# A change to a kernel

A Trainium2 kernel in Tile. Each change is traced through the code before it is run; then its result is given, and at the end why.

## The inputs

From the reference program:

~~~python
D_MODEL = 1024
BATCH = 1
SEQ = 256
DEPTH = 2
GRID_W = 64
CTX_LEN = 256
EPS = 1e-6
N_MOD = 9
MIX_W = D_MODEL
POOL_W = MIX_W // 4
GLA_W = MIX_W // 4
ATT_W = MIX_W // 4
FNET_W = MIX_W - POOL_W - GLA_W - ATT_W
POOL_WINDOWS = (2, 4, 8, 16)
POOL_GW = POOL_W // len(POOL_WINDOWS)
GLA_HEADS = 4
GLA_DV = GLA_W // GLA_HEADS
GLA_DK = GLA_DV // 2
GLA_RANK = 16
GLA_TAU = 16.0
GLA_CHUNK = 64
ATT_HD = 64
ATT_QH = ATT_W // ATT_HD
ATT_KVH = 2
ATT_GROUP = ATT_QH // ATT_KVH
ROPE_FREQS = ATT_HD // 4
ROPE_THETA = 10000.0
Q_BLOCK = 128
FNET_HEADS = 4
FNET_HD = FNET_W // FNET_HEADS
D_FF = 2816
PROJ_SIZES = (POOL_W,
              GLA_HEADS * GLA_DK, GLA_HEADS * GLA_DK, GLA_W, GLA_RANK, GLA_RANK, GLA_W,
              ATT_QH * ATT_HD, ATT_KVH * ATT_HD, ATT_KVH * ATT_HD,
              FNET_W)
D_IN = sum(PROJ_SIZES)
kernel_name = 'hybrid_parallel_group_diffusion_block'
_drawn_inputs = setup_inputs
def setup_inputs(seed: int = 0) -> dict:
    key = jax.random.key(seed)
    ks = jax.random.split(key, 24)
    f32 = jnp.float32
    L, D = DEPTH, D_MODEL
    def nrm(k, shape, s):
        return jax.random.normal(k, shape, f32) * s
    return {
        'x': nrm(ks[0], (BATCH, SEQ, D), 1.0),
        'c': nrm(ks[1], (BATCH, D), 1.0),
        'ctx': nrm(ks[2], (BATCH, CTX_LEN, D), 1.0),
        'c_ctx': nrm(ks[3], (D,), 1.0),
        'w_mod': nrm(ks[4], (L, D, N_MOD * D), 0.5 * D ** -0.5),
        'b_mod': nrm(ks[5], (L, N_MOD * D), 0.01),
        'norm_g': 1.0 + nrm(ks[6], (L, 3, D), 0.02),
        'ffn_wg': nrm(ks[7], (L, 2, D, D_FF), D ** -0.5),
        'ffn_wu': nrm(ks[8], (L, 2, D, D_FF), D ** -0.5),
        'ffn_wd': nrm(ks[9], (L, 2, D_FF, D), D_FF ** -0.5),
        'w_in': nrm(ks[10], (L, D, D_IN), D ** -0.5),
        'w_out': nrm(ks[11], (L, MIX_W, D), MIX_W ** -0.5),
        'pool_w': nrm(ks[12], (L, len(POOL_WINDOWS), POOL_GW, POOL_GW), POOL_GW ** -0.5),
        'pool_scale': 1.0 + nrm(ks[13], (L, POOL_W), 0.1),
        'gla_wa': nrm(ks[14], (L, 2, GLA_RANK, GLA_HEADS * GLA_DK), GLA_RANK ** -0.5),
        'gla_ba': nrm(ks[15], (L, 2, GLA_HEADS * GLA_DK), 0.1),
        'gla_norm': 1.0 + nrm(ks[16], (L, GLA_DV), 0.02),
        'att_qnorm': 1.0 + nrm(ks[17], (L, ATT_HD), 0.02),
        'att_knorm': 1.0 + nrm(ks[18], (L, ATT_HD), 0.02),
        'fnet_w': nrm(ks[19], (L, FNET_W, FNET_W), FNET_W ** -0.5),
        'final_norm': 1.0 + nrm(ks[20], (D,), 0.02),
    }
def setup_inputs(seed=0):
    import zlib
    import numpy as np
    out = dict(_drawn_inputs(seed))
    spreads = {}
    factors = {'b_mod': 4.073,
     'norm_g': 5.725,
     'pool_scale': 2.929,
     'gla_ba': 8.0,
     'gla_norm': 8.0,
     'att_qnorm': 8.0,
     'att_knorm': 8.0,
     'final_norm': 2.955}
    for name, (base, spread) in spreads.items():
        noise = np.random.default_rng([zlib.crc32(name.encode()), seed]).standard_normal(out[name].shape)
        drawn = base * np.exp(spread * noise) if base else spread * noise
        out[name] = __import__('jax').numpy.asarray(drawn.astype(out[name].dtype))
    for name, factor in factors.items():
        out[name] = (out[name] * factor).astype(out[name].dtype)
    return out
~~~

## The kernel

This version passes the check below. Parts that the changes do not touch are left out, as marked.

~~~python
from contextlib import ExitStack
import numpy as np
import concourse.bass as bass
import concourse.tile as tile
from concourse import mybir
from concourse._compat import with_exitstack
F32 = mybir.dt.float32
F32R = mybir.dt.float32r
U8 = mybir.dt.uint8
AF = mybir.ActivationFunctionType
ALU = mybir.AluOpType
AX = mybir.AxisListType
PSUM = bass.MemoryType.PSUM
P = 128
D = 1024
KB = D // P
NL = 256
T = 512
EPS = 1e-6
DFF = 2816
PARTS = ((0, 8), (8, 8), (16, 6))
LEVELS = (64, 32, 16, 8, 4, 2, 1)
CONST_COLS = (("trif", 128), ("trib", 128), ("strf", 128), ("strb", 128), ("hm", 256))
MIXC = sum(n for _, n in CONST_COLS)
def constants():
# ... lines 26 to 48 left out
    an = 2 * np.pi * ((n[:, None] * n[None, :]) % NL) / NL
    sc = 1.0 / np.sqrt(256.0 * 64.0)
    dn = np.concatenate([np.cos(an) * sc, np.sin(an) * sc], axis=1)
    dn = dn.reshape(2, P, 512).transpose(1, 0, 2).reshape(P, 1024)
    m = np.arange(64)
# ... lines 54 to 73 left out
def backbone_kernel(ctx: ExitStack, tc: tile.TileContext, a: dict, out: bass.AP):
    nc = tc.nc
    V, A, TE, SY = nc.vector, nc.scalar, nc.tensor, nc.sync
    cpool = ctx.enter_context(tc.tile_pool(name="cpool", bufs=1))
    wpool = ctx.enter_context(tc.tile_pool(name="wpool", bufs=3))
    npool = ctx.enter_context(tc.tile_pool(name="npool", bufs=1))
    ps = ctx.enter_context(tc.tile_pool(name="ps", bufs=4, space=PSUM))
    uid = [0]
    def nm(s):
        uid[0] += 1
        return f"{s}_{uid[0]}"
    def bank(tag="mm", lab="b"):
        bufs = {"mm": 5, "aux": 3}[tag]
        return ps.tile([P, 512], F32, tag=tag, name=nm(lab), bufs=bufs)
    base = cpool.tile([P, 6 * P], F32, name="base")
    SY.dma_start(base, a["k_base"])
    ident = base[:, 0:P]
    sel = base[:, P:5 * P].rearrange("p (c q) -> p c q", c=4)
    ones = base[:, 5 * P:6 * P]
    mhalf = cpool.tile([P, 8], F32, name="mhalf")
    V.memset(mhalf, -0.5)
    oneb = cpool.tile([P, 1], F32, name="oneb")
    V.memset(oneb, 1.0)
    xT = cpool.tile([P, KB, T], F32, name="xT")
    modT = [cpool.tile([P, 9, KB, 2], F32, name=f"modT{l}") for l in range(2)]
    gsc = [cpool.tile([P, 3, KB, 2], F32, name=f"gsc{l}") for l in range(2)]
    gate = [cpool.tile([P, 2, KB, 2], F32, name=f"gate{l}") for l in range(2)]
    scc = cpool.tile([P, KB, 2], F32, name="scc")
    vt = [cpool.tile([P, P], F32, name=f"vt{i}") for i in range(2)]
    with tc.tile_pool(name="start", bufs=1) as sp:
        vrow = [sp.tile([P, P], F32, name=f"vrow{l}") for l in range(2)]
# ... lines 105 to 107 left out
        SY.dma_start(vrow[0][72:96, :], a["norm_g"][0].rearrange("g (r q) -> (g r) q", q=P))
        SY.dma_start(vrow[0][96:104, :], a["c"].rearrange("o (r q) -> (o r) q", q=P))
        SY.dma_start(vrow[0][104:112, :], a["c_ctx"].rearrange("(r q) -> r q", q=P))
        SY.dma_start(vrow[0][112:120, :], a["final_norm"].rearrange("(r q) -> r q", q=P))
        SY.dma_start(vrow[1][0:72, :], a["b_mod"][1].rearrange("(r q) -> r q", q=P))
        SY.dma_start(vrow[1][72:96, :], a["norm_g"][1].rearrange("g (r q) -> (g r) q", q=P))
        SY.dma_start(vrow[1][96:100, :], a["pool_scale"].rearrange("l (r q) -> (l r) q", q=P))
        for l in range(2):
            pt = bank("aux", lab="pt")
            TE.transpose(pt[:, 0:P], vrow[l], ident)
            V.tensor_copy(vt[l], pt[:, 0:P])
        A.activation(scc, vt[0][:, 96:112].rearrange("p (v k) -> p k v", v=2), AF.Silu)
        for s, nmx in ((0, "x"), (1, "ctx")):
            for t in range(2):
                xr = sp.tile([P, D], F32, tag="xr", name=nm("xr"), bufs=4)
                SY.dma_start(xr, a[nmx][0, t * P:(t + 1) * P, :])
                for hf in range(2):
                    pt = bank("aux", lab="pt")
                    for k in range(4):
                        TE.transpose(pt[:, k * P:(k + 1) * P], xr[:, (4 * hf + k) * P:(4 * hf + k + 1) * P], ident)
                    c0 = s * NL + t * P
                    V.tensor_copy(xT[:, 4 * hf:4 * hf + 4, c0:c0 + P],
                                  pt.rearrange("p (k q) -> p k q", k=4))
        pm = [bank("mm") for _ in range(4)]
        for kb in range(KB):
            wm = sp.tile([P, 2048], F32, tag="wm", name=nm("wm"), bufs=3)
            SY.dma_start(wm, a["w_mod"][0, kb * P:(kb + 1) * P, 0:2048])
            for j in range(4):
                TE.matmul(pm[j][0:2, :], scc[:, kb, :], wm[:, j * 512:(j + 1) * 512],
                          start=(kb == 0), stop=(kb == KB - 1))
        mrow = sp.tile([2, 2048], F32, name="mrow")
        for j in range(4):
            A.copy(mrow[:, j * 512:(j + 1) * 512], pm[j][0:2, :])
        pt = bank("aux", lab="pt")
        for j in range(16):
            TE.transpose(pt[:, 2 * j:2 * j + 2], mrow[:, j * P:(j + 1) * P], ident[0:2, 0:2])
        V.tensor_tensor(modT[0][:, 0:2].rearrange("p m k v -> p (m k) v"),
                        pt[:, 0:32].rearrange("p (j v) -> p j v", v=2),
                        vt[0][:, 0:16, None].broadcast_to((P, 16, 2)), ALU.add)
    xtra = []
    turn = {"raw": 0, "hi": 0}
    def pick(tag, nb, nx):
        turn[tag] += 1
        if xtra and turn[tag] % (nb + nx) >= nb:
            return dict(pool=xtra[-1], tag="x" + tag, bufs=nx)
        return dict(pool=wpool, tag=tag, bufs=nb)
    def wload(src, n):
        k = pick("raw", 2, 2)
        raw = k.pop("pool").tile([P, 8, 256], F32, name=nm("raw"), **k)
        SY.dma_start(raw[:, 0:n, 0:src.shape[1]], src.rearrange("(k p) c -> p k c", p=P))
        return raw
    def wtiles():
        k = pick("hi", 3, 2)
        pool, tag = k.pop("pool"), k.pop("tag")
        return (pool.tile([P, 8, P], F32R, tag=tag, name=nm("hi"), **k),
                pool.tile([P, 8, P], F32R, tag=tag + "l", name=nm("lo"), **k))
    def wsplit(raw, n, c0):
        hi, lo = wtiles()
        A.copy(hi[:, 0:n, :], raw[:, 0:n, c0:c0 + P])
        V.tensor_tensor(lo[:, 0:n, :], raw[:, 0:n, c0:c0 + P], hi[:, 0:n, :].bitcast(F32), ALU.subtract)
        return hi, lo
    def mm3(o, whl, ahl, kbs, n, tok0=0, first=True, last=True, k0=0):
        wh, wl = whl
        ah, al = ahl
        for q, kb in enumerate(kbs):
            st = first and q == 0
            sp_ = last and q == len(kbs) - 1
            mh = ah[:, k0 + kb, tok0:tok0 + n]
            TE.matmul(o, wh[:, kb, :], mh, start=st, stop=False)
            TE.matmul(o, wh[:, kb, :], al[:, k0 + kb, tok0:tok0 + n], start=False, stop=False)
            TE.matmul(o, wl[:, kb, :], mh, start=False, stop=sp_)
    def mod_finish(l, m0, m1, nv=2):
        for m in range(m0, m1):
            if m in (1, 4, 7):
                g = m // 3
                V.scalar_tensor_tensor(gsc[l][:, g, :, 0:nv], modT[l][:, m, :, 0:nv], 1.0,
                                       vt[l][:, 72 + 8 * g:80 + 8 * g, None].broadcast_to((P, KB, nv)),
                                       op0=ALU.add, op1=ALU.mult)
            if m in (2, 8):
                V.tensor_scalar_mul(gate[l][:, m // 6, :, 0:nv], modT[l][:, m, :, 0:nv], 0.5)
    mod_finish(0, 0, 2)
    class Mods:
        def __init__(self, pool, l, m0, m1):
            self.pool, self.l, self.m0, self.m1 = pool, l, m0, m1
            self.red = pool.tile([P, 9, 2, 32], F32, tag=f"red{m0}", name=nm("red"))
            self.steps = self._steps()
        def nvec(self, m):
            return 1 if self.l == 1 and m >= 5 else 2
        def _steps(self):
            l = self.l
            for m in range(self.m0, self.m1):
                nv = self.nvec(m)
                acc = [self.pool.tile([P, D], F32, tag=f"acc{v}", name=nm("acc")) for v in range(nv)]
                for kb in range(KB):
                    wm = self.pool.tile([P, D], F32, tag="wmb", name=nm("wmb"), bufs=2)
                    SY.dma_start(wm, a["w_mod"][l, kb * P:(kb + 1) * P, m * D:(m + 1) * D])
                    for v in range(nv):
                        if kb == 0:
                            V.tensor_scalar_mul(acc[v], wm, scc[:, kb, v:v + 1])
                        else:
                            V.scalar_tensor_tensor(acc[v], wm, scc[:, kb, v:v + 1], acc[v],
                                                   op0=ALU.mult, op1=ALU.add)
                    if kb < KB - 1:
                        yield
                for v in range(nv):
                    tr = self.pool.tile([P, D], F32, tag="tr", name=nm("tr"))
                    V.transpose(tr, acc[v])
                    V.tensor_reduce(self.red[:, m, v, :], tr.rearrange("p (b j) -> p b j", j=32),
                                    axis=AX.X, op=ALU.add)
                yield
            groups = [(self.m0, self.m1, self.nvec(self.m0))]
            for g0, g1, nv in groups:
                pt = bank("aux", lab="pt")
                n = (g1 - g0) * nv * KB
                for m in range(g0, g1):
                    for c in range(4):
                        o = (m - g0) * nv * KB
                        TE.matmul(pt[:, o:o + nv * KB],
                                  sel[:, c, :],
                                  self.red[:, m, 0:nv].rearrange("p v (k c) -> p v k c", c=4)[:, :, :, c],
                                  start=(c == 0), stop=(c == 3))
                V.tensor_tensor(modT[l][:, g0:g1, :, 0:nv],
                                pt[:, 0:n].rearrange("p (m v k) -> p m k v", v=nv, k=KB),
                                vt[l][:, g0 * KB:g1 * KB].rearrange("p (m k) -> p m k", k=KB)[:, :, :, None]
                                .broadcast_to((P, g1 - g0, KB, nv)), ALU.add)
                mod_finish(l, g0, g1, nv)
            yield
        def run(self, n=1):
            for _ in range(n):
                if next(self.steps, "end") == "end":
                    return False
            return True
    def rsqrt(out, ps, tmp, scale):
        n = out.shape[-1]
        V.tensor_scalar(tmp, ps, scale, EPS, op0=ALU.mult, op1=ALU.add)
        nc.gpsimd.tensor_tensor(out, tmp, mhalf[:, 0:n], ALU.pow)
    class Stats:
        def __init__(self, S):
            self.S, self.n = S, len(S) * NL
            self.acc = npool.tile([P, T], F32, tag="ssacc", name=nm("ssacc"))
            self.sq = None
            self.pb = {}
            self.rr = {}
        def add(self, kb, s=None):
            c = slice(0, self.n) if s is None else slice(s * NL, (s + 1) * NL)
            if kb == 0:
                A.activation(self.acc[:, c], xT[:, kb, c], AF.Square)
                return
            if kb < KB - 1:
                sq = npool.tile([P, T], F32, tag="sq", name=nm("sq"))
                A.activation(sq[:, c], xT[:, kb, c], AF.Square)
                V.tensor_tensor(self.acc[:, c], self.acc[:, c], sq[:, c], ALU.add)
                return
            if self.sq is None:
                self.sq = npool.tile([P, T], F32, tag="sqz", name=nm("sqz"))
            A.activation(self.sq[:, c], xT[:, kb, c], AF.Square)
        def fin(self, s, bc=True):
            pt = bank("aux", lab="ss")
            for k in range(2):
                c = slice((2 * s + k) * P, (2 * s + k + 1) * P)
                TE.matmul(pt[:, k:k + 1], self.acc[:, c], ones[:, 0:1], start=True, stop=False)
                TE.matmul(pt[:, k:k + 1], self.sq[:, c], ones[:, 0:1], start=False, stop=True)
            ms = npool.tile([P, 2], F32, tag="ms", name=nm("ms"), bufs=2)
            rr = npool.tile([P, 2], F32, tag="rr", name=nm("rr"), bufs=2)
            rsqrt(rr, pt[:, 0:2], ms, 1.0 / D)
            self.rr[s] = rr
            if not bc:
                return
            dg = npool.tile([P, 2, P], F32, tag="dg", name=nm("dg"))
            for k in range(2):
                V.tensor_scalar_mul(dg[:, k, :], ident, rr[:, k:k + 1])
            pb = bank("aux", lab="pb")
            TE.matmul(pb[:, 0:NL], ones, dg.rearrange("p t q -> p (t q)"), start=True, stop=True)
            self.pb[s] = pb
    def adaln(st, l, g, msh):
        xh = npool.tile([P, KB, T], F32R, tag="xh", name=nm("xh"))
        xl = npool.tile([P, KB, T], F32R, tag="xl", name=nm("xl"))
        for s in st.S:
            c = slice(s * NL, (s + 1) * NL)
            for kb in range(KB):
                tt = npool.tile([P, NL], F32, tag="tt", name=nm("tt"), bufs=3)
                V.scalar_tensor_tensor(tt, xT[:, kb, c], gsc[l][:, g, kb, s:s + 1], st.pb[s][:, 0:NL],
                                       op0=ALU.mult, op1=ALU.mult)
                sh = modT[l][:, msh, kb, s:s + 1]
                A.activation(xh[:, kb, c], tt, AF.Identity, bias=sh)
                V.scalar_tensor_tensor(xl[:, kb, c], tt, sh, xh[:, kb, c].bitcast(F32),
                                       op0=ALU.add, op1=ALU.subtract)
        return xh, xl
    def residual(o, m, gt, s):
        c = slice(s * NL, (s + 1) * NL)
        V.scalar_tensor_tensor(xT[:, m, c], o[:, c], gt[:, m, s:s + 1], xT[:, m, c], op0=ALU.mult, op1=ALU.add)
    def down(m_raw, nk, order, yhl, gt, S, new, bg=()):
        n = len(S) * NL
        for mp in range(0, KB, 2):
            rd = m_raw(mp)
            if mp < KB - 2 or new is None:
                for j in range(2):
                    m = mp + j
                    po = bank(lab="po")
                    mm3(po[:, 0:n], wsplit(rd, nk, j * P), yhl, order, n)
                    for s in S:
                        residual(po, m, gt, s)
                    if new is not None:
                        new.add(m)
                    for f in bg:
                        f()
                continue
            ws = [wsplit(rd, nk, j * P) for j in range(2)]
            pos = [bank(lab="po") for j in range(2)]
            for s in S:
                for j in range(2):
                    mm3(pos[j][:, s * NL:(s + 1) * NL], ws[j], yhl, order, NL, tok0=s * NL)
                    residual(pos[j], mp + j, gt, s)
                    new.add(mp + j, s)
                new.fin(s, bc=new.bc)
    def group(outs, ahl, S):
        ah, al = ahl
        for s in S:
            c = slice(s * NL, (s + 1) * NL)
            for kb in range(KB):
                for o, (wh, wl) in outs:
                    TE.matmul(o[:, c], wh[:, kb, :], ah[:, kb, c], start=(kb == 0), stop=False)
                    TE.matmul(o[:, c], wh[:, kb, :], al[:, kb, c], start=False, stop=False)
                    TE.matmul(o[:, c], wl[:, kb, :], ah[:, kb, c], start=False, stop=(kb == KB - 1))
    def half_ffn(l, i, S, st, mods_at=None, last=False):
# ... lines 333 to 335 left out
        with tc.tile_pool(name=nm("ffn"), bufs=2) as fp, tc.tile_pool(name=nm("mods"), bufs=1) as mp_:
            xtra.append(fp)
            bga, bgb, flush = mods_at(mp_) if mods_at else ((), (), lambda: None)
            for f0, nf in PARTS:
                hh = fp.tile([P, 8, T], F32R, tag="hh", name=nm("hh"), bufs=1)
                hl = fp.tile([P, 8, T], F32R, tag="hl", name=nm("hl"), bufs=1)
                for fb in range(0, nf, 2):
                    cs = slice((f0 + fb) * P, (f0 + fb + 2) * P)
                    rg = wload(a["ffn_wg"][l, i][:, cs], KB)
                    ru = wload(a["ffn_wu"][l, i][:, cs], KB)
                    first = f0 + fb == 0
                    if first:
                        pre = [(bank(lab=x), wsplit(r, KB, c)) for x, r, c in (("pg", rg, 0), ("pu", ru, 0), ("pg", rg, P))]
                        group(pre, xhl, S)
                    for j in range(2):
                        f = fb + j
                        if first and j == 0:
                            pg, pu = pre[0][0], pre[1][0]
                        else:
                            if first:
                                pg = pre[2][0]
                            else:
                                pg = bank(lab="pg")
                                mm3(pg[:, 0:n], wsplit(rg, KB, j * P), xhl, range(KB), n)
                            pu = bank(lab="pu")
                            mm3(pu[:, 0:n], wsplit(ru, KB, j * P), xhl, range(KB), n)
                        sg = fp.tile([P, T], F32, tag="sg", name=nm("sg"))
                        hf = fp.tile([P, T], F32, tag="hf", name=nm("hf"))
                        A.activation(sg[:, 0:n], pg[:, 0:n], AF.Silu)
                        V.tensor_tensor(hf[:, 0:n], pu[:, 0:n], sg[:, 0:n], ALU.mult)
                        A.copy(hh[:, f, 0:n], hf[:, 0:n])
                        V.tensor_tensor(hl[:, f, 0:n], hf[:, 0:n], hh[:, f, 0:n].bitcast(F32), ALU.subtract)
                        for b in bga:
# ... lines 369 to 372 left out
                def rdn(mp):
                    return wload(a["ffn_wd"][l, i][f0 * P:(f0 + nf) * P, mp * P:(mp + 2) * P], nf)
# ... lines 375 to 379 left out
    def mixer(l, st):
        co = l == 0
        NQ = T if co else NL
        S = (0, 1) if co else (0,)
        TL = (0, 1, 2, 3) if co else (0, 1)
        NT = len(TL)
# ... lines 386 to 388 left out
        def pool_(name):
            return ms.enter_context(tc.tile_pool(name=nm(name), bufs=1))
        gp, ap_, fp, pp = pool_("gp"), pool_("att"), pool_("fnet"), pool_("pool")
        mix = gp.tile([P, MIXC], F32, name=nm("mix"))
# ... lines 393 to 397 left out
        lm = gp.tile([P, len(LEVELS) * P], U8, name=nm("lm"))
        lf = gp.tile([P, 2, T], F32, tag="E", name=nm("lf"), bufs=2)
# ... lines 400 to 402 left out
        rows = gp.tile([P, 3, 64], F32, name=nm("rows"))
        for k, nme in enumerate(("gla_norm", "att_qnorm", "att_knorm")):
            SY.dma_start(rows[:, k, :], a[nme][l][None, :].broadcast_to((P, 64)))
        rT = gp.tile([33, T], F32, tag="E", name=nm("rT"), bufs=2)
        waug = gp.tile([33, 256], F32, name=nm("waug"))
# ... lines 408 to 412 left out
        def proj_fm(raw, c0, dst_cb, n=T):
            o = bank(lab="pfm")
            mm3(o[:, 0:n], wsplit(raw, KB, c0), xhl, range(KB), n)
            dst_cb(o)
        def proj_tm(raw, dst_cb, tiles):
# ... lines 418 to 436 left out
        qk = gp.tile([P, 2, T], F32, name=nm("qk"))
        q_, k_ = qk[:, 0], qk[:, 1]
        raw_r = wload(wi[:, 768:896], KB)
        raw_qk = wload(wi[:, 256:512], KB)
        pre = [(bank(lab="pfm"), wsplit(r, KB, c)) for r, c in ((raw_r, 0), (raw_qk, 0), (raw_qk, P))]
        group(pre, xhl, (0, 1))
        A.copy(rT[0:32, :], pre[0][0][0:32, :])
        A.mul(q_[:, 0:NQ], pre[1][0][:, 0:NQ], 32.0 ** -0.5)
        A.copy(k_, pre[2][0])
        gt = []
        for t2 in range(2):
            pz = bank(lab="pz")
            for k in range(2):
                t = 2 * t2 + k
                TE.matmul(pz[:, k * 256:k * 256 + 256], rT[:, t * P:(t + 1) * P], waug, start=True, stop=True)
            e = gp.tile([P, 2, 256], F32, tag="AT", name=nm("e"), bufs=4)
            ef = e.rearrange("p t c -> p (t c)")
            A.activation(ef, pz, AF.Abs)
            A.activation(ef, ef, AF.Exp, scale=-1.0)
            A.activation(ef, ef, AF.Ln, bias=oneb)
            V.scalar_tensor_tensor(ef, pz, 0.0, ef, op0=ALU.min, op1=ALU.subtract)
            gt.append(e)
        def gtile(t, d):
            return gt[t // 2][:, t % 2, d * P:(d + 1) * P]
        bfb = gp.tile([P, 2, T], F32, name=nm("bfb"))
        for d, tri in ((0, cm["trif"]), (1, cm["trib"])):
            pb = bank(lab="pbt")
            for t in range(4):
                TE.matmul(pb[:, t * P:(t + 1) * P], gtile(t, d), tri, start=True, stop=True)
            A.copy(bfb[:, d], pb)
        bf, bb = bfb[:, 0], bfb[:, 1]
        raw = wload(wi[:, 512:768], KB)
        v_ = gp.tile([P, 4, 256], F32, name=nm("v"))
        proj_tm(raw, lambda t, o: A.copy(v_[:, t, :], o[:, 0:256]), range(4))
        dec = gp.tile([P, 2, 4], F32, name=nm("dec"))
        A.activation(dec[:, 0], bf.rearrange("p (t c) -> p t c", c=P)[:, :, P - 1], AF.Exp, scale=1.0 / 16)
        A.activation(dec[:, 1], bb.rearrange("p (t c) -> p t c", c=P)[:, :, 0], AF.Exp, scale=1.0 / 16)
        pk = bank(lab="pk")
        for t in range(4):
            TE.transpose(pk[:, t * P:(t + 1) * P], k_[:, t * P:(t + 1) * P], ident)
        ktm = gp.tile([P, 4, P], F32, tag="og", name=nm("ktm"))
        A.copy(ktm.rearrange("p t c -> p (t c)"), pk)
        ORD = ((2, 3, 0), (3, 2, 1))
        Sst = [[None] * 3 for _ in range(2)]
        def states(d):
            psf = bank(lab="psf")
            for k, t in enumerate(ORD[d]):
                TE.matmul(psf[:, k * P:(k + 1) * P], cm["strf" if d == 0 else "strb"], gtile(t, d),
                          start=True, stop=True)
            kx = gp.tile([P, 3, P], F32, tag="kx", name=nm("kx"), bufs=2)
            A.activation(kx.rearrange("p t c -> p (t c)"), psf[:, 0:3 * P], AF.Exp, scale=1.0 / 16)
            for k, t in enumerate(ORD[d]):
                V.tensor_tensor(kx[:, k], kx[:, k], ktm[:, t], ALU.mult)
            for k, t in enumerate(ORD[d]):
                pu = bank(lab="pus")
                TE.matmul(pu[:, 0:256], kx[:, k], v_[:, t, :], start=True, stop=True)
                sn = gp.tile([P, 256], F32, tag=f"S{d}{k}", name=nm("S"))
                V.tensor_tensor(sn, pu[:, 0:256], cm["hm"], ALU.mult)
                if k:
                    V.scalar_tensor_tensor(sn, Sst[d][k - 1], dec[:, d, t:t + 1], sn, op0=ALU.mult, op1=ALU.add)
                Sst[d][k] = sn
        rope = ap_.tile([P, 2, 2, 64], F32, name=nm("rope"))
        SY.dma_start(rope.rearrange("p a t d -> p (a t d)"), a["k_rope"])
        vK = ap_.tile([P, 4, P], F32, name=nm("vK"))
        xqk = ap_.tile([P, 4, 6, 64], F32, name=nm("xqk"))
        qkT = ap_.tile([P, 3, T], F32, name=nm("qkT"))
        msq = ap_.tile([P, 4, 2, 6], F32, name=nm("msq"))
        def prep(t, o, h0, nh):
            x = xqk[:, t, h0:h0 + nh]
            ov = o[:, 0:nh * 64].rearrange("p (h d) -> p h d", d=64)
            sq = ap_.tile([P, 4, 64], F32, tag="t1", name=nm("sq"), bufs=2)[:, 0:nh]
            if h0 == 0:
                A.copy(x.rearrange("p (b g) d -> p g b d", b=2), ov.rearrange("p (g b) d -> p g b d", b=2))
            else:
                A.copy(x, ov)
            A.activation(sq, x, AF.Square)
# ... lines 513 to 515 left out
            V.tensor_tensor(x, x, m1[:, :, None].broadcast_to((P, nh, 64)), ALU.mult)
            gr = rows[:, 1 if h0 == 0 else 2, None, :].broadcast_to((P, nh, 64))
            V.tensor_tensor(x, x, gr, ALU.mult)
            if t < 2:
                t1 = ap_.tile([P, 4, 64], F32, tag="t1", name=nm("t1"), bufs=2)[:, 0:nh]
                tv = t1.rearrange("p h (x f d) -> p h x f d", x=2, f=2)
                xv = x.rearrange("p h (x f d) -> p h x f d", x=2, f=2)
                sv = rope[:, 1, t].rearrange("p (x f d) -> p x f d", x=2, f=2)
                for f in range(2):
                    V.tensor_tensor(tv[:, :, :, f], xv[:, :, :, 1 - f],
                                    sv[:, None, :, f].broadcast_to((P, nh, 2, 16)), ALU.mult)
                V.tensor_tensor(x, x, rope[:, 0, t, None, :].broadcast_to((P, nh, 64)), ALU.mult)
                V.tensor_tensor(x, x, t1, ALU.add)
            nb = nh // 2
            pt = bank(lab="ptq")
            for b in range(nb):
                TE.transpose(pt[:, b * P:(b + 1) * P],
                             x[:, 2 * b:2 * b + 2].rearrange("p h d -> p (h d)"), ident)
            A.copy(qkT[:, h0 // 2:h0 // 2 + nb, t * P:(t + 1) * P],
                   pt[:, 0:nb * P].rearrange("p (b q) -> p b q", q=P))
        def kv_cb(t, o):
            prep(t, o, 4, 2)
            A.copy(vK[:, t, :], o[:, P:256])
        AT = {}
        def scores(kt, qt, merge):
            for h in range(4):
                pa = bank(lab="pa")
                hp = slice(32 * h, 32 * h + 32)
                for t in TL:
                    c = slice(t * P, (t + 1) * P)
                    TE.matmul(pa[:, c], kt[hp, c], qt[hp, c], start=True, stop=True, tile_position=(32 * h, 0))
                merge(h, pa)
        def base_scores():
            for h in range(4):
                AT[h] = gp.tile([P, 4, P], F32, tag="AT", name=nm("AT"), bufs=4)
            scores(k_, q_, lambda h, pa: A.mul(AT[h][:, 0:NT].rearrange("p t q -> p (t q)"), pa[:, 0:NQ], 2.0))
        def level(li):
            s = LEVELS[li]
            E = gp.tile([P, 2, T], F32, tag="E", name=nm("E"), bufs=2)
            qt, kt = E[:, 0], E[:, 1]
            def vw(x):
                return x[:, 0:NQ].rearrange("p (b h s) -> p b h s", h=2, s=s)
            nb = NQ // (2 * s)
            F, B, Q, K = vw(bf), vw(bb), vw(qt), vw(kt)
# ... lines 560 to 563 left out
            if s > 1:
# ... lines 565 to 567 left out
                V.tensor_tensor(E[:, :, 0:NQ], E[:, :, 0:NQ], qk[:, :, 0:NQ], ALU.mult)
            else:
                A.activation(qt[:, 0:NQ], qt[:, 0:NQ], AF.Exp, scale=1.0 / 16)
                V.tensor_tensor(qt[:, 0:NQ], qt[:, 0:NQ], q_[:, 0:NQ], ALU.mult)
                kt = k_
            mk = lm[:, li * P:(li + 1) * P][:, None, :].broadcast_to((P, NT, P))
            scores(kt, qt, lambda h, pa: V.copy_predicated(
                AT[h][:, 0:NT], mk, pa[:, 0:NQ].rearrange("p (t q) -> p t q", q=P)))
        yatt = xqk[:, :, 0:4].rearrange("p t h d -> p t (h d)")
        def unit(t, h):
            k0, nk = (0, 4) if t < 2 else (2, 2)
            g, b = h // 2, h % 2
            hp = slice(64 * g, 64 * g + 64)
            nn = nk * P
            sc = bank(lab="sc")
            TE.matmul(sc[:, 0:nn], qkT[hp, b, t * P:(t + 1) * P], qkT[hp, 2, k0 * P:T],
                      start=True, stop=True, tile_position=(64 * g, 0))
            mx = ap_.tile([P, 4], F32, tag="mx", name=nm("mx"), bufs=4)
            V.tensor_reduce(mx[:, 0:1], sc[:, 0:nn], axis=AX.X, op=ALU.max)
            V.tensor_scalar_mul(mx[:, 1:2], mx[:, 0:1], -0.125)
            pr = ap_.tile([P, T], F32, tag="pr", name=nm("pr"), bufs=3)
            A.activation(pr[:, 0:nn], sc[:, 0:nn], AF.Exp, bias=mx[:, 1:2], scale=0.125, accum_out=mx[:, 2:3])
            V.reciprocal(mx[:, 3:4], mx[:, 2:3])
            pt = bank(lab="pt")
            for k in range(nk):
                TE.transpose(pt[:, k * P:(k + 1) * P], pr[:, k * P:(k + 1) * P], ident)
            pT = ap_.tile([P, T], F32, tag="pT", name=nm("pT"), bufs=2)
            A.copy(pT[:, 0:nn], pt[:, 0:nn])
            po = bank("aux", lab="pv")
            for k in range(nk):
                TE.matmul(po[:, 0:64], pT[:, k * P:(k + 1) * P], vK[:, k0 + k, 64 * g:64 * g + 64],
                          start=(k == 0), stop=(k == nk - 1))
            V.tensor_scalar_mul(yatt[:, t, h * 64:h * 64 + 64], po[:, 0:64], mx[:, 3:4])
        proj_tm(wload(wi[:, 1312:1568], KB), kv_cb, range(4))
        proj_tm(wload(wi[:, 1056:1312], KB), lambda t, o: prep(t, o, 0, 4), TL)
# ... lines 603 to 611 left out
        og = gp.tile([P, 4, 256], F32, tag="og", name=nm("og"))
        proj_tm(wload(wi[:, 800:1056], KB), lambda t, o: A.copy(og[:, t, :], o[:, 0:256]), TL)
        u_ = fp.tile([P, 4, 256], F32, name=nm("u"))
        proj_tm(wload(wi[:, 1568:1824], KB), lambda t, o: A.copy(u_[:, t, :], o[:, 0:256]), TL)
        PADW = 272
        up = pp.tile([P, 2, 2, PADW], F32, name=nm("up"))
        V.memset(up.rearrange("p a b c -> p (a b) c")[:, :, 0:8], 0.0)
        V.memset(up.rearrange("p a b c -> p (a b) c")[:, :, 264:272], 0.0)
        raw = wload(wi[:, 0:256], KB)
# ... lines 621 to 623 left out
        yh = npool.tile([P, KB, T], F32R, tag="xh", name=nm("yh"))
        yl = npool.tile([P, KB, T], F32R, tag="xl", name=nm("yl"))
        def ysplit(blk, src, c=slice(0, NQ)):
            A.copy(yh[:, blk, c], src)
            V.tensor_tensor(yl[:, blk, c], src, yh[:, blk, c].bitcast(F32), ALU.subtract)
        inv = pp.tile([P, 2, NL], F32, name=nm("inv"))
        SY.dma_start(inv.rearrange("p a c -> p (a c)"), a["k_inv"])
        pw = pp.tile([P, 2, P], F32, name=nm("pw"))
# ... lines 632 to 635 left out
        Z = slice(0, len(S))
        lo_, hi_, al_ = slice(0, 64), slice(64, P), slice(0, P)
        for j in range(2):
            sa = pp.tile([P, 2, PADW], F32, tag="sa", name=nm("sa"))
            sb = pp.tile([P, 2, PADW], F32, tag="sb", name=nm("sb"))
            def addsh(o, i, pr, r0, r1, d0, d1):
                V.tensor_tensor(o[pr, Z, r0:r1], i[pr, Z, r0 + d0:r1 + d0], i[pr, Z, r0 + d1:r1 + d1], ALU.add)
            addsh(sa, up[:, j], al_, 1, 272, -1, 0)
            if j == 0:
                addsh(sb, sa, hi_, 2, 271, -1, 1)
            else:
                addsh(sb, sa, al_, 2, 271, -1, 1)
                addsh(sa, sb, al_, 4, 269, -2, 2)
                addsh(sb, sa, hi_, 8, 264, -4, 4)
            ml = pp.tile([P, 2, NL], F32, tag="ml", name=nm("ml"))
            iv = inv[:, j, None, :].broadcast_to((P, len(S), NL))
            for pr, src in ((lo_, sa), (hi_, sb)):
                V.tensor_tensor(ml[pr, Z], src[pr, Z, 8:264], iv[pr], ALU.mult)
            V.tensor_tensor(ml[:, Z], ml[:, Z], up[:, j, Z, 8:264], ALU.subtract)
            py = bank("aux", lab="pyp")
            TE.matmul(py[:, 0:NQ], pw[:, j, :], ml[:, Z].rearrange("p s c -> p (s c)"), start=True, stop=True)
            scl = vt[1][:, 96 + 2 * l + j:97 + 2 * l + j]
            A.mul(yh[:, j, 0:NQ], py[:, 0:NQ], scl)
            V.scalar_tensor_tensor(yl[:, j, 0:NQ], py[:, 0:NQ], scl, yh[:, j, 0:NQ].bitcast(F32),
                                   op0=ALU.mult, op1=ALU.subtract)
        dn = fp.tile([P, 2, 512], F32, name=nm("dn"))
        SY.dma_start(dn.rearrange("p t c -> p (t c)"), a["k_dft"][:, 0:1024])
        df = fp.tile([P, 2, 512], F32, tag="ab", name=nm("df"))
# ... lines 664 to 667 left out
        wz = fp.tile([P, 2, 2, 256], F32, name=nm("wz"))
# ... lines 669 to 673 left out
        for s in S:
            ab = fp.tile([P, 2, 512], F32, tag="ab", name=nm("ab"))
            for fb in range(2):
                pa = bank(lab="pab")
                for t in range(2):
                    TE.matmul(pa, u_[:, 2 * s + t, fb * P:(fb + 1) * P], dn[:, t, :], start=(t == 0), stop=(t == 1))
                A.copy(ab[:, fb], pa)
            for m in range(2):
                py = bank("aux", lab="pyf")
                i = 0
                for fb in range(2):
                    for z in range(2):
                        TE.matmul(py[:, 0:NL], wz[:, z, fb, m * P:(m + 1) * P], ab[:, fb, z * NL:(z + 1) * NL],
                                  start=(i == 0), stop=(i == 3))
                        i += 1
                ysplit(6 + m, py[:, 0:NL], slice(s * NL, (s + 1) * NL))
        def to_fm(src, blk0, t):
            pt = bank("aux", lab="pty")
            c = slice(t * P, (t + 1) * P)
            for j in range(2):
                TE.transpose(pt[:, j * P:(j + 1) * P], src[:, j * P:(j + 1) * P], ident)
            pv = pt[:, 0:256].rearrange("p (j q) -> p j q", j=2)
            A.copy(yh[:, blk0:blk0 + 2, c], pv)
            V.tensor_tensor(yl[:, blk0:blk0 + 2, c], pv, yh[:, blk0:blk0 + 2, c].bitcast(F32), ALU.subtract)
        for t in TL:
            to_fm(yatt[:, t], 4, t)
        qe = gp.tile([P, 2, T], F32, tag="E", name=nm("qe"), bufs=2)
# ... lines 701 to 704 left out
        mg = gp.tile([P, 4, 2, 4], F32, name=nm("mg"))
# ... lines 706 to 709 left out
        for t in TL:
            c = slice(t * P, (t + 1) * P)
            po = bank("aux", lab="pog")
            for k, (d, si) in enumerate(prev[t]):
                TE.matmul(po[:, 0:256], qe[:, d, c], Sst[d][si], start=(k == 0), stop=False)
            for h in range(4):
                TE.matmul(po[:, h * 64:h * 64 + 64], AT[h][:, t, :], v_[:, t, h * 64:(h + 1) * 64],
                          start=False, stop=(h == 3))
            pov = po[:, 0:256].rearrange("p (h d) -> p h d", d=64)
            sq = gp.tile([P, 4, 64], F32, tag="kx", name=nm("sq"), bufs=2)
            A.activation(sq, pov, AF.Square)
# ... lines 721 to 737 left out
        def at(pool):
            q = [Mods(pool, *j) for j in jobs]
            def f(n):
                acc = [0.0]
                def g():
                    acc[0] += n
                    while acc[0] >= 1:
                        acc[0] -= 1
                        while q and not q[0].run():
                            q.pop(0)
                return g
            return [f(ra)], [f(rb)], f(1000)
# ... lines 750 to 755 left out
    st = half_ffn(1, 1, (0,), st, last=True)
    with tc.tile_pool(name="fin", bufs=1) as fp:
        z = fp.tile([P, KB, NL], F32, name="z")
        for kb in range(KB):
            A.mul(z[:, kb], xT[:, kb, 0:NL], vt[0][:, 112 + kb:113 + kb])
        for t in range(2):
            o = fp.tile([P, D], F32, tag="o", name=nm("o"), bufs=2)
            for hf in range(2):
                pt = bank("aux", lab="pt")
                for k in range(4):
                    TE.transpose(pt[:, k * P:(k + 1) * P], z[:, 4 * hf + k, t * P:(t + 1) * P], ident)
                V.tensor_scalar_mul(o[:, hf * 512:(hf + 1) * 512], pt, st.rr[0][:, t:t + 1])
            SY.dma_start(out[0, t * P:(t + 1) * P, :], o)
_INS = ['x', 'c', 'ctx', 'c_ctx', 'w_mod', 'b_mod', 'norm_g', 'ffn_wg', 'ffn_wu', 'ffn_wd', 'w_in', 'w_out',
        'pool_w', 'pool_scale', 'gla_wa', 'gla_ba', 'gla_norm', 'att_qnorm', 'att_knorm', 'fnet_w', 'final_norm']
_OUTS = [((1, 256, 1024), 'float32')]
def kernel(**inputs):
# ... lines 773 to 778 left out
    for name, v in feed.items():
        arrays[f"in_{name}_dram"] = v
        args[name] = nc.dram_tensor(f"in_{name}_dram", v.shape, mybir.dt.from_np(v.dtype), kind="ExternalInput").ap()
    outs = [nc.dram_tensor(f"out_{i}_dram", shape, mybir.dt.from_np(np.dtype(dt)), kind="ExternalOutput").ap()
# ... lines 783 to 788 left out
~~~

## The check

Each version is built for the chip and then run in the instruction-level simulator with its race detector on. The run must end, and the outputs must be finite and agree with the reference within bounds. A version can fail by a data race, a semaphore race, a deadlock, NaN or inf, wrong values, a read of memory that it has not written, or a refusal by the build. The simulator fills memory that was never written with NaN and refuses most reads of bytes that still belong to an earlier tile. Tile gives a tile its slot at its first write; tiles of one tag take their slots in the order in which the code first writes them, while other ready work may be reordered; a deadlock over slots is found when the kernel is built.

## Change 1, to the kernel above

~~~diff
--- before.py
+++ after.py
@@ -83,7 +83,7 @@
         uid[0] += 1
         return f"{s}_{uid[0]}"
     def bank(tag="mm", lab="b"):
-        bufs = {"mm": 5, "aux": 3}[tag]
+        bufs = {"mm": 3, "pa": 2, "sc": 1, "pt": 1, "aux": 1}[tag]
         return ps.tile([P, 512], F32, tag=tag, name=nm(lab), bufs=bufs)
     base = cpool.tile([P, 6 * P], F32, name="base")
     SY.dma_start(base, a["k_base"])
@@ -113,7 +113,7 @@
         SY.dma_start(vrow[1][72:96, :], a["norm_g"][1].rearrange("g (r q) -> (g r) q", q=P))
         SY.dma_start(vrow[1][96:100, :], a["pool_scale"].rearrange("l (r q) -> (l r) q", q=P))
         for l in range(2):
-            pt = bank("aux", lab="pt")
+            pt = bank(("sc", "pt", "aux")[uid[0] % 3], lab="pt")
             TE.transpose(pt[:, 0:P], vrow[l], ident)
             V.tensor_copy(vt[l], pt[:, 0:P])
         A.activation(scc, vt[0][:, 96:112].rearrange("p (v k) -> p k v", v=2), AF.Silu)
@@ -122,13 +122,13 @@
                 xr = sp.tile([P, D], F32, tag="xr", name=nm("xr"), bufs=4)
                 SY.dma_start(xr, a[nmx][0, t * P:(t + 1) * P, :])
                 for hf in range(2):
-                    pt = bank("aux", lab="pt")
+                    pt = bank(("sc", "pt", "aux")[uid[0] % 3], lab="pt")
                     for k in range(4):
                         TE.transpose(pt[:, k * P:(k + 1) * P], xr[:, (4 * hf + k) * P:(4 * hf + k + 1) * P], ident)
                     c0 = s * NL + t * P
                     V.tensor_copy(xT[:, 4 * hf:4 * hf + 4, c0:c0 + P],
                                   pt.rearrange("p (k q) -> p k q", k=4))
-        pm = [bank("mm") for _ in range(4)]
+        pm = [bank(t) for t in ("mm", "mm", "pa", "pa")]
         for kb in range(KB):
             wm = sp.tile([P, 2048], F32, tag="wm", name=nm("wm"), bufs=3)
             SY.dma_start(wm, a["w_mod"][0, kb * P:(kb + 1) * P, 0:2048])
@@ -138,7 +138,7 @@
         mrow = sp.tile([2, 2048], F32, name="mrow")
         for j in range(4):
             A.copy(mrow[:, j * 512:(j + 1) * 512], pm[j][0:2, :])
-        pt = bank("aux", lab="pt")
+        pt = bank(("sc", "pt", "aux")[uid[0] % 3], lab="pt")
         for j in range(16):
             TE.transpose(pt[:, 2 * j:2 * j + 2], mrow[:, j * P:(j + 1) * P], ident[0:2, 0:2])
         V.tensor_tensor(modT[0][:, 0:2].rearrange("p m k v -> p (m k) v"),
@@ -217,7 +217,7 @@
                 yield
             groups = [(self.m0, self.m1, self.nvec(self.m0))]
             for g0, g1, nv in groups:
-                pt = bank("aux", lab="pt")
+                pt = bank(("sc", "pt", "aux")[uid[0] % 3], lab="pt")
                 n = (g1 - g0) * nv * KB
                 for m in range(g0, g1):
                     for c in range(4):
@@ -262,7 +262,7 @@
                 self.sq = npool.tile([P, T], F32, tag="sqz", name=nm("sqz"))
             A.activation(self.sq[:, c], xT[:, kb, c], AF.Square)
         def fin(self, s, bc=True):
-            pt = bank("aux", lab="ss")
+            pt = bank("sc", lab="ss")
             for k in range(2):
                 c = slice((2 * s + k) * P, (2 * s + k + 1) * P)
                 TE.matmul(pt[:, k:k + 1], self.acc[:, c], ones[:, 0:1], start=True, stop=False)
@@ -276,7 +276,7 @@
             dg = npool.tile([P, 2, P], F32, tag="dg", name=nm("dg"))
             for k in range(2):
                 V.tensor_scalar_mul(dg[:, k, :], ident, rr[:, k:k + 1])
-            pb = bank("aux", lab="pb")
+            pb = bank(("pt", "aux")[s], lab="pb")
             TE.matmul(pb[:, 0:NL], ones, dg.rearrange("p t q -> p (t q)"), start=True, stop=True)
             self.pb[s] = pb
     def adaln(st, l, g, msh):
@@ -303,7 +303,7 @@
             if mp < KB - 2 or new is None:
                 for j in range(2):
                     m = mp + j
-                    po = bank(lab="po")
+                    po = bank(("mm", "pa")[j], lab="po")
                     mm3(po[:, 0:n], wsplit(rd, nk, j * P), yhl, order, n)
                     for s in S:
                         residual(po, m, gt, s)
@@ -313,7 +313,7 @@
                         f()
                 continue
             ws = [wsplit(rd, nk, j * P) for j in range(2)]
-            pos = [bank(lab="po") for j in range(2)]
+            pos = [bank(("mm", "pa")[j], lab="po") for j in range(2)]
             for s in S:
                 for j in range(2):
                     mm3(pos[j][:, s * NL:(s + 1) * NL], ws[j], yhl, order, NL, tok0=s * NL)
@@ -345,7 +345,7 @@
                     ru = wload(a["ffn_wu"][l, i][:, cs], KB)
                     first = f0 + fb == 0
                     if first:
-                        pre = [(bank(lab=x), wsplit(r, KB, c)) for x, r, c in (("pg", rg, 0), ("pu", ru, 0), ("pg", rg, P))]
+                        pre = [(bank("pa" if x == "pu" else "mm", lab=x), wsplit(r, KB, c)) for x, r, c in (("pg", rg, 0), ("pu", ru, 0), ("pg", rg, P))]
                         group(pre, xhl, S)
                     for j in range(2):
                         f = fb + j
@@ -357,7 +357,7 @@
                             else:
                                 pg = bank(lab="pg")
                                 mm3(pg[:, 0:n], wsplit(rg, KB, j * P), xhl, range(KB), n)
-                            pu = bank(lab="pu")
+                            pu = bank("pa", lab="pu")
                             mm3(pu[:, 0:n], wsplit(ru, KB, j * P), xhl, range(KB), n)
                         sg = fp.tile([P, T], F32, tag="sg", name=nm("sg"))
                         hf = fp.tile([P, T], F32, tag="hf", name=nm("hf"))
@@ -445,7 +445,7 @@
         A.copy(k_, pre[2][0])
         gt = []
         for t2 in range(2):
-            pz = bank(lab="pz")
+            pz = bank("pa", lab="pz")
             for k in range(2):
                 t = 2 * t2 + k
                 TE.matmul(pz[:, k * 256:k * 256 + 256], rT[:, t * P:(t + 1) * P], waug, start=True, stop=True)
@@ -460,7 +460,7 @@
             return gt[t // 2][:, t % 2, d * P:(d + 1) * P]
         bfb = gp.tile([P, 2, T], F32, name=nm("bfb"))
         for d, tri in ((0, cm["trif"]), (1, cm["trib"])):
-            pb = bank(lab="pbt")
+            pb = bank("pa", lab="pbt")
             for t in range(4):
                 TE.matmul(pb[:, t * P:(t + 1) * P], gtile(t, d), tri, start=True, stop=True)
             A.copy(bfb[:, d], pb)
@@ -471,7 +471,7 @@
         dec = gp.tile([P, 2, 4], F32, name=nm("dec"))
         A.activation(dec[:, 0], bf.rearrange("p (t c) -> p t c", c=P)[:, :, P - 1], AF.Exp, scale=1.0 / 16)
         A.activation(dec[:, 1], bb.rearrange("p (t c) -> p t c", c=P)[:, :, 0], AF.Exp, scale=1.0 / 16)
-        pk = bank(lab="pk")
+        pk = bank("pa", lab="pk")
         for t in range(4):
             TE.transpose(pk[:, t * P:(t + 1) * P], k_[:, t * P:(t + 1) * P], ident)
         ktm = gp.tile([P, 4, P], F32, tag="og", name=nm("ktm"))
@@ -479,7 +479,7 @@
         ORD = ((2, 3, 0), (3, 2, 1))
         Sst = [[None] * 3 for _ in range(2)]
         def states(d):
-            psf = bank(lab="psf")
+            psf = bank("pa", lab="psf")
             for k, t in enumerate(ORD[d]):
                 TE.matmul(psf[:, k * P:(k + 1) * P], cm["strf" if d == 0 else "strb"], gtile(t, d),
                           start=True, stop=True)
@@ -488,7 +488,7 @@
             for k, t in enumerate(ORD[d]):
                 V.tensor_tensor(kx[:, k], kx[:, k], ktm[:, t], ALU.mult)
             for k, t in enumerate(ORD[d]):
-                pu = bank(lab="pus")
+                pu = bank("pa", lab="pus")
                 TE.matmul(pu[:, 0:256], kx[:, k], v_[:, t, :], start=True, stop=True)
                 sn = gp.tile([P, 256], F32, tag=f"S{d}{k}", name=nm("S"))
                 V.tensor_tensor(sn, pu[:, 0:256], cm["hm"], ALU.mult)
@@ -527,7 +527,7 @@
                 V.tensor_tensor(x, x, rope[:, 0, t, None, :].broadcast_to((P, nh, 64)), ALU.mult)
                 V.tensor_tensor(x, x, t1, ALU.add)
             nb = nh // 2
-            pt = bank(lab="ptq")
+            pt = bank("pt", lab="ptq")
             for b in range(nb):
                 TE.transpose(pt[:, b * P:(b + 1) * P],
                              x[:, 2 * b:2 * b + 2].rearrange("p h d -> p (h d)"), ident)
@@ -539,7 +539,7 @@
         AT = {}
         def scores(kt, qt, merge):
             for h in range(4):
-                pa = bank(lab="pa")
+                pa = bank("pa", lab="pa")
                 hp = slice(32 * h, 32 * h + 32)
                 for t in TL:
                     c = slice(t * P, (t + 1) * P)
@@ -579,7 +579,7 @@
             g, b = h // 2, h % 2
             hp = slice(64 * g, 64 * g + 64)
             nn = nk * P
-            sc = bank(lab="sc")
+            sc = bank("sc", lab="sc")
             TE.matmul(sc[:, 0:nn], qkT[hp, b, t * P:(t + 1) * P], qkT[hp, 2, k0 * P:T],
                       start=True, stop=True, tile_position=(64 * g, 0))
             mx = ap_.tile([P, 4], F32, tag="mx", name=nm("mx"), bufs=4)
@@ -588,7 +588,7 @@
             pr = ap_.tile([P, T], F32, tag="pr", name=nm("pr"), bufs=3)
             A.activation(pr[:, 0:nn], sc[:, 0:nn], AF.Exp, bias=mx[:, 1:2], scale=0.125, accum_out=mx[:, 2:3])
             V.reciprocal(mx[:, 3:4], mx[:, 2:3])
-            pt = bank(lab="pt")
+            pt = bank("pt", lab="pt")
             for k in range(nk):
                 TE.transpose(pt[:, k * P:(k + 1) * P], pr[:, k * P:(k + 1) * P], ident)
             pT = ap_.tile([P, T], F32, tag="pT", name=nm("pT"), bufs=2)
@@ -652,7 +652,7 @@
             for pr, src in ((lo_, sa), (hi_, sb)):
                 V.tensor_tensor(ml[pr, Z], src[pr, Z, 8:264], iv[pr], ALU.mult)
             V.tensor_tensor(ml[:, Z], ml[:, Z], up[:, j, Z, 8:264], ALU.subtract)
-            py = bank("aux", lab="pyp")
+            py = bank(lab="pyp")
             TE.matmul(py[:, 0:NQ], pw[:, j, :], ml[:, Z].rearrange("p s c -> p (s c)"), start=True, stop=True)
             scl = vt[1][:, 96 + 2 * l + j:97 + 2 * l + j]
             A.mul(yh[:, j, 0:NQ], py[:, 0:NQ], scl)
@@ -679,7 +679,7 @@
                     TE.matmul(pa, u_[:, 2 * s + t, fb * P:(fb + 1) * P], dn[:, t, :], start=(t == 0), stop=(t == 1))
                 A.copy(ab[:, fb], pa)
             for m in range(2):
-                py = bank("aux", lab="pyf")
+                py = bank(lab="pyf")
                 i = 0
                 for fb in range(2):
                     for z in range(2):
@@ -761,7 +761,7 @@
         for t in range(2):
             o = fp.tile([P, D], F32, tag="o", name=nm("o"), bufs=2)
             for hf in range(2):
-                pt = bank("aux", lab="pt")
+                pt = bank(("sc", "pt", "aux")[uid[0] % 3], lab="pt")
                 for k in range(4):
                     TE.transpose(pt[:, k * P:(k + 1) * P], z[:, 4 * hf + k, t * P:(t + 1) * P], ident)
                 V.tensor_scalar_mul(o[:, hf * 512:(hf + 1) * 512], pt, st.rr[0][:, t:t + 1])
~~~

### Trace

1. The diff in order.
 - `bank`: tags become mm 3, pa 2, sc 1, pt 1, aux 1, where they were mm 5 and aux 3.
 - Start transposes (`vt`, `xT`, `mrow`), the `Mods` reduction and the final transposes: tag is `("sc","pt","aux")[uid[0] % 3]`.
 - `pm`: mm, mm, pa, pa.
 - `fin`: `ss` in sc; `pb` in pt for s=0, aux for s=1.
 - `down`: `po` and `pos` in mm for j=0, pa for j=1.
 - `half_ffn`: `pu` in pa, `pg` stays in mm.
 - Mixer: `pz`, `pbt`, `pk`, `psf`, `pus` and the `scores` bank in pa; `ptq` in pt.
 - `unit`: `sc` in sc, `pt` in pt; `pv` keeps aux.
 - `pyp`, `pyf`: aux to mm. `pty`, `pog` keep aux, now with one slot.
 No shape, engine, operand or matmul flag changes.

2. Space and names. 3+2+1+1+1 = 8 tiles of [P,512] fp32, each 2048 bytes a partition. The Trainium skill's PSUM page gives 8 banks of 2 KiB, so the sum fits exactly. Every tag string passed is a key of the dict: mm, pa, sc, pt, aux. In `Mods` and elsewhere `uid[0] % 3` is 0, 1 or 2. `("pt","aux")[s]` meets only s in (0, 1).

3. Start section. Can a rotating tag ask for a held bank? Each iteration transposes into `pt` and the next line, `V.tensor_copy(...)`, is its last reader, so one slot per tag suffices whatever uid gives. The argument `uid[0] % 3` is evaluated before `nm` raises uid, so the choice is definite. A repeated tag only waits for that copy.

4. `pm`. Four banks are open through kb = 0..7: two of three mm slots, both pa slots. No other mm or pa tile is created before the four `A.copy(mrow...)`. Over kb = 0..7 each bank gets its own accumulation group, one start and one stop. The `mrow` transpose then takes sc, pt or aux, free after the `xT` copies.

5. `fin`. `ss` in sc: the two column groups run one after the other, k=0 with start and stop, then k=1. The second start clears bits of the bank but no data, and k=0 is finished by then. `rsqrt` reads `pt[:, 0:2]` in its first `V.tensor_scalar`, which frees sc. So for its sc slot fin(1) after fin(0) waits only on that. `pb[0]` then holds pt and `pb[1]` holds aux until `adaln` reads `st.pb[s][:, 0:NL]`; the two never compete for a slot.

6. Does anything first-write pt or aux between `fin` and the `adaln` that frees them? In `down` the callbacks `for f in bg` sit in the branch with `mp < KB - 2 or new is None`, so mp = 0, 2, 4 run them and mp = 6, where `fin` is called, does not. The callbacks in the f loop come with the next `hh` part, which consumes `xhl` and therefore follows `adaln`. That closes the visible callbacks.

7. One remaining writer is `flush`, which is `f(1000)` and drains every pending `Mods`. If it were written after the last `down` with steps still pending, the reduction's `pt` could fall on pt or aux while `pb` held it, and `adaln` may need the `gsc` that this reduction produces. With three aux slots a third was free; now only sc would be. The position of `flush()` and the rates `ra`, `rb` are in omitted lines, so this is an exposure, not a shown cycle. If the flush is before `down`, or finds its queue empty, no conflict exists.

8. `half_ffn`, first pass. `pre` takes mm, pa, mm: two of three mm, one of two pa. `group` fills all three. At j=0, `A.activation(sg, pg)` and the multiply by `pu` evacuate. At j=1, `pg` is `pre[2][0]` and `pu` is the second pa slot. Later passes take one mm and one pa per f; with f = 1, 11, 21 the next slot waits on the Silu or the multiply of an earlier f, neither of which needs the later bank.

9. `down`. In the ordinary branch one bank at a time is filled and read by `residual`. In the last, `pos` holds one mm and one pa over both s. For s=0 columns 0:256 are accumulated and read, then s=1 restarts on 256:512; the start clears bits in the bank, but the first half is already complete and consumed. `fin` takes sc and pt or aux, not mm or pa. At most two wide banks are held, so no circle.

10. Mixer head. `pre` takes three "pfm" banks, all mm, exactly three. Are others held then? The earlier mm tiles visible outside the mixer are `pm`'s, read by `A.copy(mrow...)`, and `down`'s and `half_ffn`'s, read by `residual` or the Silu. `group` writes the three in fixed order, then three evacuations (`rT`, `q_`, `k_`) need no further bank. Closed. `proj_tm`'s body is omitted; how many mm banks it holds at once cannot be read, so nothing is concluded from it.

11. GLA parts. `pz` twice: read by `A.activation(ef, pz, AF.Abs)` and `V.scalar_tensor_tensor(ef, pz, ...)`, two slots for two trips. `pbt` and `pk` end with `A.copy`. `states`: `psf` is read by the Exp before `kx` is used; `pus` for k = 0, 1, 2 is read by the `hm` multiply, so k=2 reuses a released slot. `scores`: h = 0..3 takes slots in turn, h=2 waiting on h=0's `merge`, which needs only `AT[0]` and the mask.

12. `prep`. `ptq` in pt is emptied by `A.copy(qkT...)`. The projected bank `o` is read in `A.copy(x...)` and, in `kv_cb`, again after `prep` by `A.copy(vK...)`. Does `o` waiting on `prep` circle back? `ptq` is in another tag, so its transposes never wait on an mm slot. This separation removes a dependency.

13. `unit`. sc is read by the max and by the Exp; pt is written only after `pr`, and read by `A.copy(pT)`; aux `pv` is read by the final scaling. The next unit's sc may begin once the Exp ends. The chain sc, pt, aux is one way. For t<2, nn = 512, one full bank; for t≥2, 256 columns.

14. Aux with one slot. Could `pog` be alive when `pty` is wanted? `to_fm` reads an SBUF source built from `pog`, so the data direction favours reads of `po` before it; the exact lines after `A.activation(sq, pov, AF.Square)` are omitted. For `yatt`, each `pty` is emptied by `yh` and `yl` before the next t. `pyp` and `pyf` in mm are each read by a scalar and a vector line; `pab` shares mm and is emptied by `A.copy(ab...)`.

15. Last section. `z` transposes rotate tags and each is read by `V.tensor_scalar_mul(o...)`; any leftover `pb` there has no later reader, so its slot frees.

16. Cross-engine safety. The same Tile objects carry the dependencies; two live tiles never share a bank, so between different tiles the skill's PSUM collision rule is met by slot ownership, and no read of unwritten columns is added.

17. Weighing: slot counts are the only thing altered. Every visible holder releases without needing a bank of its own tag. The riskiest new access is the `Mods` reduction's bank against `pb` in pt and aux, closed for the visible callbacks by `if mp < KB - 2 or new is None`; the flush position stays unseen. The forecast is a pass, with a slot deadlock as the main alternative.

Verdict before the run: it passes the check (chance of passing: 76 in 100).

### Result

The version passed the check.

## Why change 1 passed

A near version deadlocked:

~~~text
DeadlockException: Deadlock detected!
Tile b_18_164 (needed by I-170, InstMatmult from kernel.py::136) is waiting for a slot of tag 'mm' of pool 'ps' (bufs=3); all of that tag's slots are held by b_15_161, b_16_162, b_17_163.
Tile wm_22_183 (needed by I-184, InstDMACopy from kernel.py::134) is waiting for a slot of tag 'wm' of pool 'start' (bufs=3); all of that tag's slots are held by wm_19_165, wm_20_171, wm_21_177.
Tile raw_118_740 (needed by I-741, InstDMACopy from kernel.py::157) is waiting for a slot of tag 'raw' of pool 'wpool' (bufs=2); all of that tag's slots are held by raw_70_364, raw_95_588.
[cut]
~~~

From that version to this one:

~~~diff
--- before.py
+++ after.py
@@ -114,5 +114,5 @@
         SY.dma_start(vrow[1][96:100, :], a["pool_scale"].rearrange("l (r q) -> (l r) q", q=P))
         for l in range(2):
-            pt = bank("aux", lab="pt")
+            pt = bank(("sc", "pt", "aux")[uid[0] % 3], lab="pt")
             TE.transpose(pt[:, 0:P], vrow[l], ident)
             V.tensor_copy(vt[l], pt[:, 0:P])
@@ -123,5 +123,5 @@
                 SY.dma_start(xr, a[nmx][0, t * P:(t + 1) * P, :])
                 for hf in range(2):
-                    pt = bank("aux", lab="pt")
+                    pt = bank(("sc", "pt", "aux")[uid[0] % 3], lab="pt")
                     for k in range(4):
                         TE.transpose(pt[:, k * P:(k + 1) * P], xr[:, (4 * hf + k) * P:(4 * hf + k + 1) * P], ident)
@@ -129,5 +129,5 @@
                     V.tensor_copy(xT[:, 4 * hf:4 * hf + 4, c0:c0 + P],
                                   pt.rearrange("p (k q) -> p k q", k=4))
-        pm = [bank("mm") for _ in range(4)]
+        pm = [bank(t) for t in ("mm", "mm", "pa", "pa")]
         for kb in range(KB):
             wm = sp.tile([P, 2048], F32, tag="wm", name=nm("wm"), bufs=3)
@@ -139,5 +139,5 @@
         for j in range(4):
             A.copy(mrow[:, j * 512:(j + 1) * 512], pm[j][0:2, :])
-        pt = bank("aux", lab="pt")
+        pt = bank(("sc", "pt", "aux")[uid[0] % 3], lab="pt")
         for j in range(16):
             TE.transpose(pt[:, 2 * j:2 * j + 2], mrow[:, j * P:(j + 1) * P], ident[0:2, 0:2])
@@ -218,5 +218,5 @@
             groups = [(self.m0, self.m1, self.nvec(self.m0))]
             for g0, g1, nv in groups:
-                pt = bank("aux", lab="pt")
+                pt = bank(("sc", "pt", "aux")[uid[0] % 3], lab="pt")
                 n = (g1 - g0) * nv * KB
                 for m in range(g0, g1):
@@ -762,5 +762,5 @@
             o = fp.tile([P, D], F32, tag="o", name=nm("o"), bufs=2)
             for hf in range(2):
-                pt = bank("aux", lab="pt")
+                pt = bank(("sc", "pt", "aux")[uid[0] % 3], lab="pt")
                 for k in range(4):
                     TE.transpose(pt[:, k * P:(k + 1) * P], z[:, 4 * hf + k, t * P:(t + 1) * P], ident)
~~~

The easiest place to break was the set of four accumulators `pm`. All four stay open through the `kb` loop: each gets `start=(kb == 0)` and `stop=(kb == KB - 1)`, and is read only afterwards by `A.copy(mrow[:, j * 512:(j + 1) * 512], pm[j][0:2, :])`. With mm cut to 3 slots, four tiles of that tag cannot be live together. `pm = [bank(t) for t in ("mm", "mm", "pa", "pa")]` asks for two of mm's three slots and both of pa's.

The near version kept `pm = [bank("mm") for _ in range(4)]`. Its message shows this: `b_18_164`, needed by a matmul, waits for tag 'mm' (bufs=3), whose slots are held by `b_15_161`, `b_16_162`, `b_17_163`, the first three `pm` tiles. They are released only after their kb=7 matmuls and the `mrow` copies, and from kb=3 on those matmuls need `wm` tiles, whose three slots are held by `wm_19_165`, `wm_20_171`, `wm_21_177`, which the fourth tile's matmuls still have to read. The wait on `wm` closes this circle, and the wait on `raw` probably follows from it. The unmodified kernel was protected by mm having 5 slots.

The rule, from the message and the code: tiles of one tag that must be live together may not outnumber its bufs. The other differing lines rotate single-use `pt` tiles among sc, pt and aux; no printed line of the message, which is cut, blames the old tags there.

On a chip. No chip run of this version is shown, and a pass in the simulator leaves that open.

The trace in hindsight. Step 4 decided it: two mm and two pa slots held through `kb` 0 to 7, with no other mm or pa tile before the copies. That recounts correctly. Step 2's total, 3+2+1+1+1 = 8 banks, is also right.

Step 17 is false in part. "slot counts are the only thing altered" leaves out the tags that step 1 lists as moved. "Every visible holder releases without needing a bank of its own tag" does not hold for `pm`: its first mm tile is released only after the second mm tile has been written, and likewise in pa, which is safe only because both fit. In step 8, "f = 11, 21" can only mean block numbers `f0 + f`; the code's `f` stops at 7. The doubt of step 7 (flush against `pb`) is settled for the build by the pass, though its lines stay unseen; likewise `proj_tm` in step 10 and the `pog` lines in step 14, which rested on left-out code.

To carry over. When a change cuts a PSUM tag's bufs, count the tiles of that tag that must be live together, here those whose accumulation groups stay open across one loop; that number must fit the new bufs or be spread over other tags.
